# A change to a kernel

A Trainium2 kernel in raw Bass. Each change is traced through the code before it is run; then its result is given, and at the end why.

## The inputs

From the reference program:

~~~python
D_MODEL = 1024
BATCH = 1
SEQ = 256
DEPTH = 1
MEM_LEN = 256
ATT_HEADS = 8
ATT_HEAD_DIM = 64
ATT_WIDTH = ATT_HEADS * ATT_HEAD_DIM
MOBA_BLOCK = 256
MOBA_TOPK = 3
QUERY_CHUNK = 32
REL_BUCKETS = 32
REL_MAX_DIST = 128
CONV_WIDTH = D_MODEL // 2
CONV_K = 3
XATT_HEADS = 4
XATT_HEAD_DIM = 128
XATT_WIDTH = XATT_HEADS * XATT_HEAD_DIM
N_BRANCH = 3
N_EXPERTS = 32
TOP_K = 4
D_EXPERT = D_MODEL
SWIGLU_LIMIT = 7.0
SWIGLU_ALPHA = 1.702
ROUTE_BLOCK = 128
EPS = 1e-5
NEG = -1e30
IN_COLS = 3 * ATT_WIDTH + 3 * CONV_WIDTH + XATT_WIDTH + N_BRANCH * D_MODEL
kernel_name = "hybrid_moba_shortconv_xattn_moe"
_drawn_inputs = setup_inputs
def setup_inputs(seed: int = 0) -> dict:
    key = jax.random.key(seed)
    ks = jax.random.split(key, 24)
    f32 = jnp.float32
    L = DEPTH
    def nrm(k, shape, fan_in):
        return jax.random.normal(k, shape, f32) * (fan_in ** -0.5)
    def gain(k, shape):
        return 1.0 + 0.05 * jax.random.normal(k, shape, f32)
    return {
        "x": jax.random.normal(ks[0], (BATCH, SEQ, D_MODEL), f32),
        "mem": jax.random.normal(ks[1], (BATCH, MEM_LEN, D_MODEL), f32),
        "rel_bias": 0.3 * jax.random.normal(ks[2], (REL_BUCKETS, ATT_HEADS), f32),
        "norm_mix_g": gain(ks[3], (L, D_MODEL)),
        "w_in": nrm(ks[4], (L, D_MODEL, IN_COLS), D_MODEL),
        "b_gate": 0.1 * jax.random.normal(ks[5], (L, N_BRANCH, D_MODEL), f32),
        "conv_w": nrm(ks[6], (L, CONV_K, CONV_WIDTH), CONV_K),
        "norm_mem_g": gain(ks[7], (L, D_MODEL)),
        "w_mem_kv": nrm(ks[8], (L, D_MODEL, 2 * XATT_WIDTH), D_MODEL),
        "w_br_att": nrm(ks[9], (L, ATT_WIDTH, D_MODEL), ATT_WIDTH),
        "w_br_conv": nrm(ks[10], (L, CONV_WIDTH, D_MODEL), CONV_WIDTH),
        "w_br_xatt": nrm(ks[11], (L, XATT_WIDTH, D_MODEL), XATT_WIDTH),
        "w_out": nrm(ks[12], (L, D_MODEL, D_MODEL), D_MODEL),
        "norm_ffn_g": gain(ks[13], (L, D_MODEL)),
        "w_router": nrm(ks[14], (L, D_MODEL, N_EXPERTS), D_MODEL),
        "b_router": 0.01 * jax.random.normal(ks[15], (L, N_EXPERTS), f32),
        "w_gu": nrm(ks[16], (L, N_EXPERTS, D_MODEL, 2 * D_EXPERT), D_MODEL),
        "b_gu": 0.01 * jax.random.normal(ks[17], (L, N_EXPERTS, 2 * D_EXPERT), f32),
        "w_down": nrm(ks[18], (L, N_EXPERTS, D_EXPERT, D_MODEL), D_EXPERT),
        "b_down": 0.01 * jax.random.normal(ks[19], (L, N_EXPERTS, D_MODEL), f32),
        "norm_final_g": gain(ks[20], (D_MODEL,)),
    }
def setup_inputs(seed=0):
    import zlib
    import numpy as np
    out = dict(_drawn_inputs(seed))
    spreads = {}
    factors = {'norm_mem_g': 3.748, 'b_router': 3.136, 'b_gu': 8.0, 'b_down': 8.0}
    for name, (base, spread) in spreads.items():
        noise = np.random.default_rng([zlib.crc32(name.encode()), seed]).standard_normal(out[name].shape)
        drawn = base * np.exp(spread * noise) if base else spread * noise
        out[name] = __import__('jax').numpy.asarray(drawn.astype(out[name].dtype))
    for name, factor in factors.items():
        out[name] = (out[name] * factor).astype(out[name].dtype)
    return out
~~~

## The kernel

This version passes the check below. Parts that the changes do not touch are left out, as marked.

~~~python
import concourse.bass as bass
from concourse import mybir
import numpy as np
import math
from contextlib import ExitStack
P = 128
D = 1024
S = 256
M = 256
ATT_H, ATT_D = 8, 64
X_H, X_D = 4, 128
CONV = 512
E = 32
TOPK = 4
BUCKETS = 32
MAX_DIST = 128
EPS = 1e-5
NEG = -1e30
LIMIT = 7.0
ALPHA = 1.702
F = D
KC = D // P
TT = S // P
SLOTS = 64
PASSES = S // SLOTS
STEPS = PASSES * E
TOEP = 3 * P - 1
RING = 16
PIECE = 2048
DRING = 4
QA, KA, VA, CB, CC, CU, QX, GL = 0, 512, 1024, 1536, 2048, 2560, 3072, 3584
PROJ = ([("w_mem_kv", 256 * j) for j in (2, 3, 0, 1)]
        + [("w_in", col + 256 * j) for col in (QA, KA, VA, CC, CU, QX, CB) for j in range(2)])
BRANCHES = [(1, "w_br_conv"), (0, "w_br_att"), (2, "w_br_xatt")]
GROUPS = [(b, w, half) for b, w in BRANCHES for half in range(2)]
N_PROJ = len(PROJ)
FIRST_HEAD = N_PROJ - ATT_H
N_MIX = N_PROJ + 3 * len(GROUPS) + 4
FIRST_CONV = PROJ.index(("w_in", CU))
HEADS = ATT_H + X_H
MIX_RING = 8
LAST_PIECE_SLOT = 12
def merged_tile(n):
    return GROUPS[n // 2][2] * 4 + (n % 2) * 2
def mixer_slot(p):
    return LAST_PIECE_SLOT if p == N_MIX - 1 else (p + 1 - (N_MIX - MIX_RING)) % MIX_RING
def mixer_loads(p):
    return sum(mixer_slot(q) == mixer_slot(p) for q in range(p + 1))
def loads_before(slot):
    return sum(mixer_slot(q) == slot for q in range(N_MIX))
C_ID, C_TRI, C_SLOT, C_HALF, C_PICK = 0, P, 2 * P, 3 * P, 4 * P
C_KEPT = C_PICK + STEPS + 1
def shape_constants():
# ... lines 54 to 57 left out
    c[:, C_SLOT:C_SLOT + P] = np.tile(np.arange(1, SLOTS + 1), 2)[None]
# ... lines 59 to 72 left out
def trunk_layer(nc, a, out, scratch):
    ctx = ExitStack()
    with ctx:
        build(nc, a, out, scratch, ctx)
def build(nc, a, out, scratch, ctx):
# ... lines 78 to 81 left out
    ALU = mybir.AluOpType
    ACT = mybir.ActivationFunctionType
    AX = mybir.AxisListType
    def sb(name, shape, dt=fp32):
        return nc.alloc_sbuf_tensor(name, shape, dt)
    at_of = {}
    def region(name, shape):
        tensor = sb(name, shape)
        at_of[name] = nc.sbuf_base - 4 * math.prod(shape[1:])
        return tensor
    def rounded(name, shape, where, at):
        return nc.alloc_sbuf_tensor_at(name, shape, fp32r, offset=at_of[where] + 4 * at)
    ring = region("ring", [P, RING, PIECE])
    dring = region("dring", [P, DRING, PIECE])
# ... lines 96 to 105 left out
                                   offset=at_of["region_r"] + 4 * 5384)
    cols = sb("cols", [P, 60])
    zero = sb("zero", [P, 2])
    stats = sb("stats", [P, 3, HEADS, 2])
    norm = sb("norm", [P, 4, 8])
    more_i32 = sb("more_i32", [1, 1], i32)
    ident = consts[:, C_ID:C_ID + P]
    before = consts[:, C_TRI:C_TRI + P]
    slot_no = consts[:, C_SLOT:C_SLOT + P]
    half_of = consts[:, C_HALF:C_HALF + P]
    pick = consts[:, C_PICK:C_KEPT]
    g_mix, g_mem, g_ffn = cols[:, 0:8], cols[:, 8:16], cols[:, 16:24]
    b_gate = cols[:, 24:48]
    conv_w = cols[:, 48:60]
    top, negtop, sums = stats[:, 0], stats[:, 1], stats[:, 2]
    w_high = [rounded(f"w_high{n}", [P, PIECE], "ring", (13 + n) * PIECE) for n in range(3)]
    w_low = [rounded(f"w_low{n}", [P, PIECE], "ring", n * PIECE) for n in range(LAST_PIECE_SLOT + 1)]
    hT = dring[:, 0, :].rearrange("p (c t) -> p c t", c=KC)
    hT_low = rounded("hT_low", [P, KC, S], "dring", 0)
    hT_high = rounded("hT_high", [P, KC, S], "dring", PIECE)
    memT = dring[:, 2, :].rearrange("p (c t) -> p c t", c=KC)
    memT_low = rounded("memT_low", [P, KC, M], "dring", 2 * PIECE)
    memT_high = rounded("memT_high", [P, KC, M], "dring", 3 * PIECE)
    qk = dring[:, 2, :].rearrange("p (c t) -> p c t", c=8)
    y_att_high = rounded("y_att_high", [P, 4, S], "dring", 2 * PIECE)
    y_att_low = rounded("y_att_low", [P, 4, S], "dring", 2 * PIECE + 1024)
    merged = dring[:, 3, :].rearrange("p (c t) -> p c t", c=KC)
    merged_low = rounded("merged_low", [P, KC, S], "dring", 3 * PIECE)
    merged_high = rounded("merged_high", [P, KC, S], "region_r", 0)
    mem_nat = region_x[:, :].rearrange("p (t d) -> p t d", t=TT)
    qx = region_x[:, 0:1024].rearrange("p (c t) -> p c t", c=X_H)
    kx = region_x[:, 1024:2048].rearrange("p (c t) -> p c t", c=X_H)
    y_x_high = rounded("y_x_high", [P, X_H, S], "region_x", 0)
    y_x_low = rounded("y_x_low", [P, X_H, S], "region_x", 1024)
    x2 = mem_nat
    x_nat = region_h[:, :].rearrange("p (t d) -> p t d", t=TT)
    probs = [region_h[:, 512 * n:512 * n + 512] for n in range(2)]
    probsT = [region_h[:, 1024 + 512 * n:1024 + 512 * n + 512] for n in range(2)]
    x_again = x_nat
# ... lines 145 to 149 left out
    bias = region_r[:, 0:2048].rearrange("p (h k) -> p h k", h=ATT_H)[:, :, ::-1]
# ... lines 151 to 156 left out
    sig = [region_r[:, 5128 + 512 * n:5640 + 512 * n] for n in range(2)]
# ... lines 158 to 193 left out
    bank = [nc.alloc_psum_tensor(f"bank{n}", [P, 512], fp32) for n in range(8)]
    acc = [bank[0:2], bank[2:4]]
    gate_ps, lin_ps, tr_ps, y_ps = bank[4], bank[5], bank[6], bank[7]
    def sem(name):
        return ctx.enter_context(nc.semaphore(name))
# ... lines 199 to 209 left out
    pieces_used, downs_used = sem("pieces_used"), sem("downs_used")
# ... lines 211 to 220 left out
    conv_high, conv_parts, y_att_high_ready = sem("conv_high"), sem("conv_parts"), sem("y_att_high_ready")
    merged_high_ready, merged_parts = sem("merged_high_ready"), sem("merged_parts")
    x_rstd_ready = sem("x_rstd_ready")
    cols_sb, dist_sb, mean_done, normed = sem("cols_sb"), sem("dist_sb"), sem("mean_done"), sem("normed")
    proj_sb, att_scores_read, top_ready = sem("proj_sb"), sem("att_scores_read"), sem("top_ready")
    probs_ready, merged_sb, x2_sb, h2_sb = sem("probs_ready"), sem("merged_sb"), sem("x2_sb"), sem("h2_sb")
    x2T_sb, logit_parts_sb, w_rt_ready, counting_ready = sem("x2T_sb"), sem("logit_parts_sb"), sem("w_rt_ready"), sem("counting_ready")
    h2_scale_ready, place_ready = sem("h2_scale_ready"), sem("place_ready")
    best_ready, mask_sb, weights_sb, wexpT_sb = sem("best_ready"), sem("mask_sb"), sem("weights_sb"), sem("wexpT_sb")
    passes_ready = sem("passes_ready")
    gat_ready, sca_ready, sel_ready, xg_sb = sem("gat_ready"), sem("sca_ready"), sem("sel_ready"), sem("xg_sb")
    g_ready, up_read, hid_half, hid_ready = sem("g_ready"), sem("up_read"), sem("hid_half"), sem("hid_ready")
    scaT_sb, y_ready = sem("scaT_sb"), sem("y_ready")
    fin_sb, gained_out, dve_step = sem("fin_sb"), sem("gained_out"), sem("dve_step")
    last_half_squared = sem("last_half_squared")
    last_slot_in, y_first_half, scale_ready, scaled = sem("last_slot_in"), sem("y_first_half"), sem("scale_ready"), sem("scaled")
    x2T_copied = sem("x2T_copied")
    sq_done, root_done, exp_done, probsT_sb = sem("sq_done"), sem("root_done"), sem("exp_done"), sem("probsT_sb")
    y_att_sb, gates_sb, router_exp = sem("y_att_sb"), sem("gates_sb"), sem("router_exp")
    sig_ready, hidT_sb, w_slot_ready, y_high = sem("sig_ready"), sem("hidT_sb"), sem("w_slot_ready"), sem("y_high")
    block = ctx.enter_context(nc.Block())
    @block.sync
    def _(sp):
        def mixer_piece(p, src, chunks):
            if p >= MIX_RING:
                sp.wait_ge(pieces_used, p - MIX_RING + 1)
            q = mixer_slot(p)
            sp.dma_start(ring[:, q, :].rearrange("p (c n) -> p c n", c=chunks), src).then_inc(piece_in[q], 16)
        def up_chunks(expert, slot, c, n):
            m, k = c // 4, c % 4
            sp.dma_start(ring[:, slot:slot + n, :].rearrange("p k n -> p (k n)"),
                         a["w_gu"][0, bass.ds(expert, 1), m * 512:(m + 1) * 512, :]
                         .rearrange("e (p k) n -> p (e k n)", k=4)[:, k * PIECE:(k + n) * PIECE]).then_inc(piece_in[slot], 16)
        sp.dma_start(consts[:, 0:P], a["consts"][:, 0:P]).then_inc(ident_in, 16)
        first = ring[:, mixer_slot(0), :].rearrange("p (c n) -> p c n", c=KC)
        first_src = a["w_mem_kv"][0, :, PROJ[0][1]:PROJ[0][1] + 256].rearrange("(c p) n -> p c n", p=P)
        for t in range(TT):
# ... lines 258 to 284 left out
        def expert_up(expert, slot0, uses, n=4):
            for c in range(0, KC, n):
                sp.wait_ge(pieces_used, uses + c + n - 1)
                up_chunks(expert, slot0 + c, c, n)
        def down_slots(expert, j, n):
            m, k = j // 2, j % 2
            sp.dma_start(dring[:, j:j + n, :].rearrange("p k n -> p (k n)"),
                         a["w_down"][0, bass.ds(expert, 1), m * 512:(m + 1) * 512, :]
                         .rearrange("e (p k) n -> p (e k n)", k=4)[:, k * PIECE:(k + n) * PIECE]).then_inc(down_in[j], 16)
        def expert_down(expert, uses, n=2):
            for j in range(0, DRING, n):
                sp.wait_ge(downs_used, uses + j + n - 1)
                down_slots(expert, j, n)
        sp.wait_ge(pieces_used, N_PROJ + 12)
        down_slots(0, 2, 1)
        for c in range(0, KC, 2):
            sp.wait_ge(pieces_used, N_MIX - MIX_RING + 1 + c)
            up_chunks(1, c, c, 2)
            if c == 2:
                down_slots(0, 0, 1)
                down_slots(0, 1, 1)
        up_chunks(0, 14, 6, 2)
        sp.wait_ge(pieces_used, N_MIX)
        up_chunks(0, 12, 4, 2)
        down_slots(0, 3, 1)
        sp.wait_ge(passes_ready, 1)
        more = sp.value_load(more_i32[0:1, 0:1], min_val=0, max_val=PASSES - 1)
        for expert, slot0 in ((2, 8), (3, 0)):
            for c in range(KC):
                sp.wait_ge(pieces_used, N_MIX + (expert - 2) * KC + c + 1)
                up_chunks(expert, slot0 + c, c, 1)
        expert_down(1, 1)
        for c, n in ((0, 1), (1, 1), (2, 1), (3, 1), (4, 2), (6, 2)):
            sp.wait_ge(pieces_used, N_MIX - RING + 33 + c + n - 1)
            up_chunks(4, 8 + c, c, n)
        expert_down(2, 5)
# ... lines 321 to 328 left out
        def half_up(expert, h):
            sp.wait_ge(pieces_used, ups + expert * KC + 4 * h + 3)
            up_chunks(expert, 8 * (1 - expert % 2) + 4 * h, 4 * h, 4)
        for expert in range(E - 10, E - 5):
# ... lines 333 to 340 left out
        expert_up(E - 2, 8, ups + (E - 2) * KC, 2)
        sp.wait_ge(pieces_used, more * (KC * E) + (KC * (E - 2) + N_MIX))
        sp.dma_start(b_down, a["b_down"][0]).then_inc(b_down_in, 16)
        expert_down(E - 3, downs + (E - 3) * DRING)
        for c, n in ((0, 2), (2, 2), (4, 2), (6, 1), (7, 1)):
            sp.wait_ge(pieces_used, ups + (E - 1) * KC + c + n - 1)
            up_chunks(E - 1, c, c, n)
        expert_down(E - 2, downs + (E - 2) * DRING, 1)
# ... lines 349 to 353 left out
        for k, landed in ((2, down_in[DRING - 1]), (3, last_slot_in)):
            sp.dma_start(dring[:, DRING - 1, (k - 2) * D:(k - 1) * D], last_rows[:, k, :]).then_inc(landed, 16)
        sp.dma_start(gain_out, a["norm_final_g"].unsqueeze(0).broadcast_to([P, D])).then_inc(final_gain_in, 16)
        for half in range(2):
# ... lines 358 to 363 left out
    def _(pool):
        pool.wait_ge(dist_sb, 1)
        pool.dma_start(scratch[:, 0:TOEP], bias_of_dist).then_inc(scratch_out, 16)
        pool.wait_ge(scratch_out, 16)
        pool.dma_start(region_r[:, 0:2048].rearrange("p (h k) -> p h k", h=ATT_H), bass.AP(scratch.tensor, 0, [[1, P], [384, ATT_H], [1, 2 * P]])).then_inc(bias_in, 16)
        pool.wait_ge(conv_parts, 2)
        pool.dma_start(b_gu, a["b_gu"]).then_inc(b_gu_in, 16)
        pool.wait_ge(merged_sb, 2 * len(GROUPS))
        pool.dma_start(w_rt, a["w_router"][0].rearrange("(c p) e -> p c e", p=P)).then_inc(router_in, 16)
        pool.dma_start(b_rt, a["b_router"].broadcast_to([P, E])).then_inc(router_in, 16)
        pool.dma_start(g_fours.rearrange("p (m k) -> p m k", k=4),
                       bass.AP(a["rows"].tensor, 16 * P, [[4, P], [512, 2], [1, 4]])).then_inc(g_fours_in, 16)
    @block.scalar
    def _(act):
# ... lines 378 to 381 left out
        def square_sums(src, into, n, t):
            act.activation(into[:, t, :], src[:, t, :], ACT.Square, accum_out=norm[:, n, t:t + 1]).then_inc(sq_done, 1)
        def root(n):
            act.wait_ge(mean_done, n + 2)
            act.activation(norm[:, n, 4:6], norm[:, n, 2:4], ACT.Sqrt).then_inc(root_done, 1)
        def w_high_part(p):
            if p >= N_MIX:
                return
            q = mixer_slot(p)
            act.wait_ge(piece_in[q], 16 * mixer_loads(p))
            if p >= 3:
                act.wait_ge(pieces_used, p - 2)
            act.activation(w_high[p % 3][:, :], ring[:, q, :], ACT.Copy).then_inc(w_high_ready, 1)
        def act_high_part(u, src, dst):
            act.wait_ge(gained, u + 1)
            t, half = u % 4 // 2, u % 2
            cut = (slice(None), slice(4 * half, 4 * half + 4), slice(t * P, (t + 1) * P))
            act.activation(dst[cut], src[cut], ACT.Copy).then_inc(act_high, 1)
        def w_high_half_part(half, ready):
            cut = slice(half * 1024, half * 1024 + 1024)
            act.activation(w_high[0][:, cut], ring[:, mixer_slot(0), cut], ACT.Copy).then_inc(ready, 1)
# ... lines 403 to 436 left out
        def probsT_copy(hh):
            act.wait_ge(probsT_done, hh + 1)
            n = 384 if hh < ATT_H else 512
            act.activation(probsT[hh % 2][:, 0:n], bank[4][:, 0:n], ACT.Copy).then_inc(probsT_sb, 1)
        def pv_high(hh):
            if hh < ATT_H and hh % 2 == 0:
                return
            u, dst = ((hh // 2, y_att_high[:, hh // 2, :]) if hh < ATT_H else
                      (hh - ATT_H // 2, y_x_high[:, hh - ATT_H, :]))
            act.wait_ge(pv_done, u + 1)
            act.activation(dst, bank[5][:, 0:256], ACT.Copy).then_inc(y_att_high_ready, 1)
        def heads(j):
            if 0 <= j - 3 < ATT_H:
                pv_high(j - 3)
            if 0 <= j - 2 < HEADS:
                probsT_copy(j - 2)
            if ATT_H <= j - 3 < HEADS:
                pv_high(j - 3)
            if 0 <= j < HEADS:
                exp(j)
        for p in range(N_PROJ):
            if p == 2:
                for u in range(4):
                    act_high_part(4 + u, hT, hT_high)
            if p:
                w_high_part(p + 3)
            if PROJ[p][0] == "w_in" and CB <= PROJ[p][1] < CC:
                k = (PROJ[p][1] - CB) // P
                act.wait_ge(proj_sb, p + 1)
                act.activation(y_conv_high[:, k:k + 2, :], y_conv[:, k:k + 2, :], ACT.Copy).then_inc(conv_high, 1)
            heads(p - FIRST_HEAD)
        def sigmoid(n):
            b, _, half = GROUPS[n // 2]
            act.wait_ge(pieces_used, N_PROJ + 3 * (n // 2) + n % 2 + 1)
            if n >= 2:
                act.wait_ge(merged_sb, n - 1)
            for k in range(2):
                tile = b * 8 + half * 4 + (n % 2) * 2 + k
                last = act.activation(sig[n % 2][:, k * 256:k * 256 + 256], bank[n % 2][:, k * 256:k * 256 + 256],
                                      ACT.Sigmoid, bias=b_gate[:, tile:tile + 1])
            last.then_inc(gates_sb, 1)
        def merged_high_part(n):
            if n < 8:
                return
            tile = merged_tile(n)
            act.wait_ge(merged_sb, n + 1)
            act.activation(merged_high[:, tile:tile + 2, :], merged[:, tile:tile + 2, :], ACT.Copy)\
                .then_inc(merged_high_ready, 1)
        for g in range(len(GROUPS)):
            p = N_PROJ + 3 * g
            sigmoid(2 * g)
            w_high_part(p + 3)
            heads(ATT_H + 2 * g)
            sigmoid(2 * g + 1)
            w_high_part(p + 4)
            heads(ATT_H + 2 * g + 1)
            merged_high_part(2 * g)
            w_high_part(p + 5)
# ... lines 495 to 522 left out
        def sigmoid_of(s):
            act.wait_ge(g_ready, s + 1)
            act.activation(sg, g_sb, ACT.Sigmoid, scale=ALPHA).then_inc(sig_ready, 1)
        def hidden(s):
            act.wait_ge(hidT_done, s + 1)
            act.activation(hidT, tr_ps[:, :], ACT.Copy).then_inc(hidT_sb, 1)
        def slots(s, ps):
            act.wait_ge(scaT_done, s + 1)
            act.wait_ge(y_ready, s + 1)
            act.activation(unused, ps[:, 0:TT * P], ACT.Copy, accum_out=w_slot).then_inc(w_slot_ready, 1)
        def weighted_high(s, ps):
            act.wait_ge(downs_used, (s + 1) * DRING)
            act.wait_ge(w_slot_ready, s + 1)
            act.activation(y_parts[0:64, 0:512], ps[0:64, :], ACT.Copy, scale=w_slot[0:64, :]).then_inc(y_high, 1)
            act.activation(y_parts[64:128, 512:1024], ps[64:128, :], ACT.Copy, scale=w_slot[64:128, :])\
                .then_inc(y_high, 1)
        def one_expert(s):
            hidden(s)
            slots(s, y_ps)
            sigmoid_of(s + 1)
            weighted_high(s, y_ps)
# ... lines 544 to 578 left out
    def _(dve):
        steps = [0]
        def link(ins):
            steps[0] += 1
            ins.then_inc(dve_step, 1)
            dve.wait_ge(dve_step, steps[0])
# ... lines 585 to 588 left out
        def rstd(n):
            if n:
                dve.wait_ge(sq_done, TT * n)
            dve.tensor_scalar(norm[:, n, 2:4], norm[:, n, 0:2], 1.0 / D, EPS, ALU.mult, ALU.add).then_inc(mean_done, 1)
            dve.wait_ge(root_done, n + 1)
            ins = dve.reciprocal(norm[:, n, 6:8], norm[:, n, 4:6])
# ... lines 595 to 601 left out
        def with_gain(ps, gain, dst, half, t, done):
            g4 = gain[:, 4 * half:4 * half + 4].unsqueeze(2).broadcast_to([P, 4, P])
            dve.tensor_tensor(dst[:, 4 * half:4 * half + 4, t * P:(t + 1) * P],
                              ps[:, :].rearrange("p (c t) -> p c t", c=4), g4, ALU.mult).then_inc(done, 1)
        dve.wait_ge(cols_done, 1)
        dve.tensor_copy(cols[:, :], bank[2][:, 0:60]).then_inc(cols_sb, 1)
        def act_low_part(u, src, high, low):
            dve.wait_ge(act_high, u + 1)
            t, half = u % 4 // 2, u % 2
            cut = (slice(None), slice(4 * half, 4 * half + 4), slice(t * P, (t + 1) * P))
            dve.tensor_tensor(low[cut], src[cut], high[cut].bitcast(fp32), ALU.subtract).then_inc(hT_parts, 1)
        def w_low_part(p):
            if p >= N_MIX:
                return
            q = mixer_slot(p)
            dve.wait_ge(w_high_ready, p + 1)
            dve.tensor_tensor(w_low[q][:, :], ring[:, q, :], w_high[p % 3][:, :].bitcast(fp32), ALU.subtract)\
                .then_inc(w_low_ready, 1)
        def first_gain(u):
            dve.wait_ge(hT_done, u + 1)
            with_gain(bank[4 + u], g_mem, memT, u % 2, u // 2, gained)
        def w_low_half_part(half, high, low):
            cut = slice(half * 1024, half * 1024 + 1024)
            dve.wait_ge(high, 1)
            dve.tensor_tensor(w_low[mixer_slot(0)][:, cut], ring[:, mixer_slot(0), cut], w_high[0][:, cut].bitcast(fp32),
                              ALU.subtract).then_inc(low, 1)
# ... lines 628 to 638 left out
        for half, (high, low) in enumerate(((second_high_half, second_low_half), (w_high_ready, w_low_ready))):
            cut = slice(half * 1024, half * 1024 + 1024)
            dve.wait_ge(high, half + 1)
            dve.tensor_tensor(w_low[mixer_slot(1)][:, cut], ring[:, mixer_slot(1), cut], w_high[1][:, cut].bitcast(fp32),
                              ALU.subtract).then_inc(low, 1)
        for t in range(TT):
            dve.wait_ge(mem_in[t], 16)
# ... lines 646 to 648 left out
        def projection(u):
            dve.wait_ge(pieces_used, u + 1)
            ps = bank[u % 2][:, :].rearrange("p (k t) -> p k t", k=2)
            name, col = PROJ[u]
# ... lines 653 to 671 left out
            elif col >= CU:
                k = (col - CU) // P
                dve.wait_ge(proj_sb, u - 1)
                ins = dve.tensor_tensor(z[:, k:k + 2, 2:], ps, z[:, k:k + 2, 2:], ALU.mult)
            elif col >= CC:
                k = (col - CC) // P
                ins = dve.tensor_copy(z[:, k:k + 2, 2:], ps)
            else:
                k = (col - CB) // P
                ins = dve.tensor_tensor(y_conv[:, k:k + 2, :], ps, y_conv[:, k:k + 2, :], ALU.mult)
            ins.then_inc(proj_sb, 1)
            if name == "w_in" and col >= CU:
                dve.wait_ge(proj_sb, u + 1)
                c = u - FIRST_CONV
                link(dve.tensor_scalar(y_conv[:, c, :], z[:, c, 0:S], conv_w[:, c:c + 1], None, ALU.mult))
# ... lines 687 to 690 left out
        def head_top(hh):
            dve.wait_ge(scores_done, hh + 1)
            ps, pr = bank[2 + hh % 2], probs[hh % 2]
            if hh < ATT_H:
                if hh == 0:
                    dve.wait_ge(bias_in, 16)
                if hh >= 2:
                    dve.wait_ge(probsT_done, hh - 1)
                dve.scalar_tensor_tensor(pr[:, 0:256], ps[:, 0:256], ATT_D ** -0.5, bias[:, hh, :], ALU.mult, ALU.add)
                dve.scalar_tensor_tensor(pr[:, 256:384], ps[:, 256:384], ATT_D ** -0.5, bias[:, hh, 128:256],
                                         ALU.mult, ALU.add).then_inc(att_scores_read, 1)
                dve.wait_ge(att_scores_read, hh + 1)
                dve.tensor_reduce(top[:, hh, 0:1], pr[:, 0:256], AX.X, ALU.max)
                link(dve.tensor_reduce(top[:, hh, 1:2], pr[:, 256:384], AX.X, ALU.max))
                scale = 1.0
            else:
                link(dve.tensor_reduce(top[:, hh, :], ps[:, :].rearrange("p (t k) -> p t k", t=TT), AX.X, ALU.max))
                scale = X_D ** -0.5
            dve.tensor_scalar(negtop[:, hh, :], top[:, hh, :], -scale, None, ALU.mult).then_inc(top_ready, 1)
        def head_norm(hh):
            dve.wait_ge(exp_done, hh + 1)
            link(dve.reciprocal(top[:, hh, :], sums[:, hh, :]))
            pr = probs[hh % 2]
            cuts = (slice(0, 256), slice(256, 384 if hh < ATT_H else 512))
            for n, cut in enumerate(cuts):
                last = dve.tensor_scalar(pr[:, cut], pr[:, cut], top[:, hh, n:n + 1], None, ALU.mult)
            last.then_inc(probs_ready, 1)
        def pv_low(hh):
            if hh < ATT_H and hh % 2 == 0:
                return
            u = hh // 2 if hh < ATT_H else hh - ATT_H // 2
            high, low, k = (y_att_high, y_att_low, hh // 2) if hh < ATT_H else (y_x_high, y_x_low, hh - ATT_H)
            dve.wait_ge(y_att_high_ready, u + 1)
            dve.tensor_tensor(low[:, k, :], bank[5][:, 0:256], high[:, k, :].bitcast(fp32), ALU.subtract)\
                .then_inc(y_att_sb, 1)
        def heads_before(j):
            if 0 <= j - 4 < HEADS:
                pv_low(j - 4)
            if 0 <= j - 1 < HEADS:
                head_norm(j - 1)
        def conv_low(k):
            dve.wait_ge(conv_high, k // 2 + 1)
            dve.tensor_tensor(y_conv_low[:, k:k + 2, :], y_conv[:, k:k + 2, :],
                              y_conv_high[:, k:k + 2, :].bitcast(fp32), ALU.subtract).then_inc(conv_parts, 1)
# ... lines 735 to 737 left out
        for t in range(TT):
            dve.tensor_scalar(rstd_diag[:, t, :], ident, norm[:, 0, 6 + t:7 + t], None, ALU.mult).then_inc(diag_ready, 1)
        rstd(1)
        dve.wait_ge(x_rstd_ready, 1)
        for t in range(TT):
            dve.tensor_scalar(x_nat[:, t, :], x_nat[:, t, :], norm[:, 1, 6 + t:7 + t], None, ALU.mult).then_inc(normed, 1)
        dve.wait_ge(dist_done, 1)
        dve.tensor_copy(bias_of_dist, bank[3][0:ATT_H, 0:TOEP]).then_inc(dist_sb, 1)
        for p in range(N_PROJ):
            heads_before(p - FIRST_HEAD)
            if p:
                projection(p)
            if p >= FIRST_HEAD:
                head_top(p - FIRST_HEAD)
            if p == 2:
                for u in range(4):
                    dve.wait_ge(hT_done, 4 + u + 1)
                    with_gain(bank[4 + u], g_mix, hT, u % 2, u // 2, gained)
                    if u:
                        act_low_part(4 + u - 1, hT, hT_high, hT_low)
                act_low_part(7, hT, hT_high, hT_low)
            w_low_part(p + 3)
            if p == N_PROJ - 1:
                conv_low(0)
        def combine(n):
            g = n // 2
            tile = merged_tile(n)
            dst = merged[:, tile:tile + 2, :].rearrange("p c t -> p (c t)")
            dve.wait_ge(gates_sb, n + 1)
            if n % 2:
                dve.wait_ge(pieces_used, N_PROJ + 3 * g + 3)
            else:
                dve.wait_ge(branch_done, g + 1)
            if g < 2:
                dve.tensor_tensor(dst, bank[6 + n % 2][:, :], sig[n % 2], ALU.mult).then_inc(merged_sb, 1)
            else:
                link(dve.tensor_tensor(sig[n % 2], bank[6 + n % 2][:, :], sig[n % 2], ALU.mult))
                dve.wait_ge(merged_sb, n)
                dve.tensor_tensor(dst, dst, sig[n % 2], ALU.add).then_inc(merged_sb, 1)
        def merged_low_part(n):
            if n < 8:
                return
            tile = merged_tile(n)
            dve.wait_ge(merged_high_ready, n - 7)
            dve.tensor_tensor(merged_low[:, tile:tile + 2, :], merged[:, tile:tile + 2, :],
                              merged_high[:, tile:tile + 2, :].bitcast(fp32), ALU.subtract).then_inc(merged_parts, 1)
        heads_before(ATT_H)
        for g in range(len(GROUPS)):
            p = N_PROJ + 3 * g
            for u in range(2):
                j = ATT_H + 2 * g + u
                if j < HEADS:
                    head_top(j)
                if u == 0:
                    w_low_part(p + 3)
                heads_before(j + 1)
                if u == 0:
                    if g == 0:
                        conv_low(2)
                    w_low_part(p + 4)
                    combine(2 * g)
            merged_low_part(2 * g)
            combine(2 * g + 1)
            w_low_part(p + 5)
            merged_low_part(2 * g + 1)
        w_low_part(N_MIX - 1)
        dve.wait_ge(b_gu_in, 16)
        dve.tensor_copy(b_parts[0:64, :], b_gu[0:64, :])
        link(dve.tensor_copy(y_parts[64:128, :], b_gu[64:128, :]))
        link(dve.tensor_tensor(b_parts[64:128, :], b_gu[64:128, :], y_parts[64:128, :].bitcast(fp32), ALU.subtract))
        dve.wait_ge(router_in, 32)
        dve.tensor_tensor(w_rt, w_rt, g_ffn.unsqueeze(2).broadcast_to([P, KC, E]), ALU.mult).then_inc(w_rt_ready, 1)
        dve.wait_ge(consts_in, 16)
        dve.tensor_copy(counting[:, 0, :], before).then_inc(counting_ready, 1)
        def bias_selector(s):
            dve.tensor_scalar(sel[:, :], half_of, pick[:, bass.ds(s, 1)], None, ALU.mult).then_inc(sel_ready, 1)
        bias_selector(0)
        link(dve.memset(zero[:, :], 0.0))
# ... lines 816 to 820 left out
        for t in range(TT):
            for half in range(2):
                if 2 * t + half < 3:
                    dve.wait_ge(mixed_done, 2 * t + half + 1)
                else:
                    dve.wait_ge(pieces_used, N_MIX)
                cut = slice(half * 512, half * 512 + 512)
                dve.tensor_tensor(x2[:, t, cut], bank[2 + 2 * t + half][:, :], x_again[:, t, cut], ALU.add).then_inc(x2_sb, 1)
        for u in range(2):
            dve.wait_ge(x2T_done, u + 3)
# ... lines 831 to 846 left out
        dve.tensor_tensor(mask[:, :, :], others, logit, ALU.not_equal).then_inc(mask_sb, 1)
        dve.tensor_scalar(small[:, 0:2], best[:, :, 0], -1.0, None, ALU.mult).then_inc(best_ready, 1)
        dve.wait_ge(mask_sb, 1)
        dve.wait_ge(rank_done, 1)
        dve.scalar_tensor_tensor(place[:, :, 0:E], bank[7][:, 0:TT * E].rearrange("p (t e) -> p t e", t=TT), 1.0,
                                 mask[:, :, :], ALU.add, ALU.mult).then_inc(place_ready, 1)
        dve.wait_ge(place_ready, 1)
        def gather_matrices(s):
            dve.tensor_tensor(gat.rearrange("p t (k s) -> p t k s", k=2),
                              slot_no[:, 0:SLOTS].unsqueeze(1).unsqueeze(1).broadcast_to([P, TT, 2, SLOTS]),
                              place[:, :, bass.ds(s, 2)].unsqueeze(3).broadcast_to([P, TT, 2, SLOTS]),
                              ALU.is_equal).then_inc(gat_ready, 1)
        def gathered_half(ps, n, half):
            dve.tensor_tensor(xg[n][:, 4 * half:4 * half + 4, :], ps[:, :].rearrange("p (c s) -> p c s", c=4),
                              g_fours[:, 4 * half:4 * half + 4].unsqueeze(2).broadcast_to([P, 4, 2 * SLOTS]), ALU.mult)\
                .then_inc(xg_sb, 1)
        def scatter_matrix(s):
            for t in range(TT):
                last = dve.tensor_scalar(sca[:, t, :], slot_no, place[:, t, bass.ds(s, 1)], wexp[:, t, bass.ds(s, 1)],
                                         ALU.is_equal, ALU.mult)
            last.then_inc(sca_ready, 1)
# ... lines 868 to 874 left out
        def first_quarter(n):
            if n % 2:
                dve.wait_ge(gathered, n // 2 + 1)
            else:
                dve.wait_ge(first_gathered, n // 2 + 1)
            dve.tensor_tensor(xg[0][:, 2 * n:2 * n + 2, :],
                              (tr_ps, y_ps)[n % 2][:, 0:2 * P].rearrange("p (c s) -> p c s", c=2),
                              g_fours[:, 2 * n:2 * n + 2].unsqueeze(2).broadcast_to([P, 2, 2 * SLOTS]), ALU.mult)\
                .then_inc(xg_sb if n % 2 else first_xg_sb, 1)
# ... lines 884 to 897 left out
        last = dve.memset(place[:, :, STEPS:], -1.0)
# ... lines 899 to 903 left out
        def activations(s):
            dve.wait_ge(pieces_used, (s + 1) * KC + N_MIX)
            dve.tensor_scalar(g_sb, gate_ps[:, :], LIMIT, None, ALU.min).then_inc(g_ready, 1)
            dve.tensor_scalar(hid, lin_ps[:, :], LIMIT, -LIMIT, ALU.min, ALU.max).then_inc(up_read, 1)
            dve.wait_ge(g_ready, s + 1)
            dve.wait_ge(up_read, s + 2)
            dve.scalar_tensor_tensor(hid, hid, 1.0, g_sb, ALU.add, ALU.mult).then_inc(hid_half, 1)
            dve.wait_ge(hid_half, s + 1)
            dve.wait_ge(sig_ready, s + 1)
            dve.tensor_tensor(hid_by_row, hid_fours, sg_fours, ALU.mult).then_inc(hid_ready, 1)
        def transposed_slots(s, u, ps):
            dve.wait_ge(w_slot_ready, s + 1)
            dve.tensor_scalar(scaT[u % 2][:, :, :].rearrange("p t s -> p (t s)"), ps[:, 0:TT * P], 0.0, None,
                              ALU.not_equal).then_inc(scaT_sb, 1)
        def weighted_low(s, ps):
            dve.wait_ge(downs_used, (s + 1) * DRING)
            dve.wait_ge(y_high, s * 2 + 1)
            dve.scalar_tensor_tensor(y_parts[64:128, 0:512], ps[0:64, :], w_slot[0:64, :],
                                     y_parts[0:64, 0:512].bitcast(fp32), ALU.mult, ALU.subtract)\
                .then_inc(y_first_half, 1)
            dve.wait_ge(y_high, s * 2 + 2)
            dve.scalar_tensor_tensor(y_parts[0:64, 512:1024], ps[64:128, :], w_slot[64:128, :],
                                     y_parts[64:128, 512:1024].bitcast(fp32), ALU.mult, ALU.subtract)\
                .then_inc(y_ready, 1)
# ... lines 928 to 975 left out
    def _(pe):
        mm, transpose = pe.matmul, pe.transpose
        def parts(p, chunks, whole=True):
            if whole:
                pe.wait_ge(w_low_ready, p + 1)
            return [w.rearrange("p (c n) -> p c n", c=chunks) for w in (w_high[p % 3][:, :], w_low[mixer_slot(p)][:, :])]
        def product(dst, lhsT, rhs, at_l, at_r, first, last):
            for n, (l, r) in enumerate(((0, 0), (0, 1), (1, 0))):
                ins = mm(dst, lhsT[l][at_l], rhs[r][at_r], start=first and n == 0, stop=last and n == 2)
            return ins
        def transposed(src, u, out_bank, done):
            t, half = u // 2, u % 2
            for c in range(4):
                last = transpose(out_bank[:, c * P:(c + 1) * P], src[:, t, (4 * half + c) * P:(4 * half + c + 1) * P], ident)
            last.then_inc(done, 1)
# ... lines 991 to 1002 left out
        def first_projection():
            high, low = [w.rearrange("p (c n) -> p c n", c=KC) for w in (w_high[0][:, :], w_low[mixer_slot(0)][:, :])]
            for k in range(2):
                dst, cut = bank[0][:, k * 256:k * 256 + 256], slice(k * P, k * P + P)
                for half in range(2):
# ... lines 1008 to 1018 left out
                    for c in cs:
                        last = mm(dst, memT_high[:, c, cut], low[:, c, :], start=False, stop=(c == KC - 1))
            last.then_inc(pieces_used, 1)
        def projection(u):
            if u >= 2:
                pe.wait_ge(proj_sb, u - 1)
            if u == 1:
                pe.wait_ge(second_low_half, 1)
# ... lines 1027 to 1030 left out
            for k in range(2):
                dst, cut = bank[u % 2][:, k * 256:k * 256 + 256], slice(k * P, k * P + P)
                for c in range(KC):
# ... lines 1034 to 1037 left out
                    last = product(dst, lhsT, rhs, narrow, wide, c == 0, c == KC - 1)
            last.then_inc(pieces_used, 1)
        def scores_of_two(u):
            if u:
                pe.wait_ge(att_scores_read, 2 * u)
            else:
                pe.wait_ge(proj_sb, FIRST_HEAD)
            two = [(bank[2 + n], qk[64 * n:64 * n + 64, u, :], qk[64 * n:64 * n + 64, 4 + u, :]) for n in range(2)]
            for dst, q, k in two:
                mm(dst[:, 0:256], q[:, P:2 * P], k, start=True, stop=True)
            for dst, q, k in two:
                mm(dst[:, 256:384], q[:, 0:P], k[:, 0:P], start=True, stop=True).then_inc(scores_done, 1)
        def scores(hh):
            if hh < ATT_H + 2:
                pe.wait_ge(att_scores_read, hh - 1)
            else:
                pe.wait_ge(exp_done, hh - 1)
            for t in range(TT):
                last = mm(bank[2 + hh % 2][:, t * 256:t * 256 + 256], qx[:, hh - ATT_H, t * P:(t + 1) * P],
                          kx[:, hh - ATT_H, :], start=True, stop=True)
            last.then_inc(scores_done, 1)
        def probs_transposed(hh):
            pe.wait_ge(probs_ready, hh + 1)
            if hh:
                pe.wait_ge(probsT_sb, hh)
            pr, dst = probs[hh % 2], bank[4]
            moves = ([(0, 256), (128, 0), (256, 128)] if hh < ATT_H else
                     [(k * 256 + t * P, t * 256 + k * P) for k in range(2) for t in range(TT)])
            for to, at in moves:
                last = transpose(dst[:, to:to + P], pr[:, at:at + P], ident)
            last.then_inc(probsT_done, 1)
        def values_of_two(u):
            pe.wait_ge(probsT_sb, 2 * u + 2)
            if u:
                pe.wait_ge(y_att_sb, u)
            for at, wide, k in ((0, 256, 0), (P, P, 1)):
                for n in range(2):
                    hh = 2 * u + n
                    last = mm(bank[5][64 * n:64 * n + 64, at:256], v_att[:, k, 64 * hh:64 * hh + 64],
                              probsT[n][:, 256 * k:256 * k + wide], start=(k == 0), stop=(k == 1))
            last.then_inc(pv_done, 1)
        def values(hh):
            x = hh - ATT_H
            pe.wait_ge(probsT_sb, hh + 1)
            pe.wait_ge(y_att_sb, hh - ATT_H // 2)
            for k in range(2):
                last = mm(bank[5][:, 0:256], vx[:, k, x * P:(x + 1) * P], probsT[hh % 2][:, k * 256:k * 256 + 256],
                          start=(k == 0), stop=(k == 1))
            last.then_inc(pv_done, 1)
        def heads(j):
            if 0 <= j < ATT_H:
                if j % 2 == 0:
                    scores_of_two(j // 2)
            elif ATT_H <= j < HEADS:
                scores(j)
            if 4 <= j < ATT_H + 4 and j % 2 == 0:
                values_of_two((j - 4) // 2)
            if 0 <= j - 2 < HEADS:
                probs_transposed(j - 2)
            if ATT_H <= j - 3 < HEADS:
                values(j - 3)
        first_projection()
        pe.wait_ge(table_in, 16)
        mm(bank[3][0:ATT_H, 0:TOEP], table, hot, start=True, stop=True).then_inc(dist_done, 1)
        for p in range(N_PROJ):
            if p == 4:
                pe.wait_ge(hT_parts, 8)
            if p:
                projection(p)
            if p == 2:
                pe.wait_ge(cols_sb, 1)
                pe.wait_ge(diag_ready, TT)
                mm(bank[2][:, 0:256], all_ones, rstd_diag.rearrange("p t m -> p (t m)"), start=True, stop=True)\
                    .then_inc(rstd_row_done, 1)
                pe.wait_ge(gained, 4)
                for u in range(4):
                    pe.wait_ge(normed, u // 2 + 1)
                    transposed(x_nat, u, bank[4 + u], hT_done)
            heads(p - FIRST_HEAD)
        def gate_logits(n):
            w = parts(N_PROJ + 3 * (n // 2) + n % 2, KC)
            if n < 2:
                pe.wait_ge(proj_sb, N_PROJ - 1 + n)
            else:
                pe.wait_ge(gates_sb, n - 1)
            for k in range(2):
                for c in range(KC):
                    last = product(bank[n % 2][:, k * 256:k * 256 + 256], w, (hT_high, hT_low),
                                   (slice(None), c, slice(k * P, (k + 1) * P)), (slice(None), c, slice(0, S)),
                                   c == 0, c == KC - 1)
            last.then_inc(pieces_used, 1)
        def branch(g, second):
            b = GROUPS[g][0]
            w = parts(N_PROJ + 3 * g + 2, 4)
            y = {1: (y_conv_high, y_conv_low), 0: (y_att_high, y_att_low), 2: (y_x_high, y_x_low)}[b]
            if b == 1:
                pe.wait_ge(conv_parts, 2)
            else:
                pe.wait_ge(y_att_sb, ATT_H // 2 + (X_H if b == 2 else 0))
            if g:
                pe.wait_ge(merged_sb, 2 * g - 1 + second)
            for k in range(2):
                at = (2 * second + k) * P
                for c in range(4):
                    last = product(bank[6 + second][:, k * 256:k * 256 + 256], w, y,
                                   (slice(None), c, slice(at, at + P)), (slice(None), c, slice(0, S)), c == 0, c == 3)
            last.then_inc(pieces_used if second else branch_done, 1)
        for g in range(len(GROUPS)):
            gate_logits(2 * g)
# ... lines 1147 to 1154 left out
        for j in range(4):
# ... lines 1156 to 1160 left out
            for n, (k, t, half) in enumerate(order):
# ... lines 1162 to 1165 left out
                if j == 3 and n in (1, 3, 5):
                    last.then_inc(mixed_done, 1)
            last.then_inc(pieces_used, 1)
        def scatter(n, t, stop):
            for half in range(2):
                last = mm(acc[t][half][:, :], scaT[n][:, t, :], y_parts[:, half * 512:half * 512 + 512], start=False, stop=stop)
            return last
        def logit_parts_of(t):
            pe.wait_ge(x2T_sb if t else x2T_copied, 2)
            for c in range(KC):
                at = 32 * (c % 4)
                last = mm(bank[6 + t][at:at + 32, 0:P], w_rt[:, c, :], x2T[:, c, t * P:(t + 1) * P],
                          start=(c < 4), stop=(c >= 4))
            last.then_inc(logit_parts_done, 1)
        pe.wait_ge(merged_sb, 12)
        pe.wait_ge(gates_sb, 12)
        for u in range(4):
            pe.wait_ge(x2_sb, u + 1)
# ... lines 1184 to 1192 left out
        def bias_rows(k):
            mm((gate_ps, lin_ps)[k][:, :], sel[:, :], b_parts[:, k * 512:k * 512 + 512], start=True, stop=False)
        def start_sum(t, half):
            mm(acc[t][half][:, :], ident, x2[:, t, half * 512:half * 512 + 512], start=True, stop=False)
# ... lines 1197 to 1205 left out
        mm(bank[7][:, 2 * E:3 * E], ones, mask[:, 0, :], start=True, stop=False)
        mm(bank[7][:, 2 * E:3 * E], ones, mask[:, 1, :], start=False, stop=True).then_inc(rank_done, 1)
        start_sum(0, 1)
        def gather(ps, half):
            for c in range(4):
                for t in range(TT):
                    at = (4 * half + c) * P
                    last = mm(ps[:, c * P:(c + 1) * P], h2[:, t, at:at + P], gat[:, t, :],
                              start=(t == 0), stop=(t == TT - 1))
            last.then_inc(gathered, 1)
        def gather_quarter(n):
            for c in range(2):
                for t in range(TT):
                    at = (2 * n + c) * P
                    last = mm((tr_ps, y_ps)[n % 2][:, c * P:(c + 1) * P], h2[:, t, at:at + P], gat[:, t, :],
                              start=(t == 0), stop=(t == TT - 1))
            last.then_inc(gathered if n % 2 else first_gathered, 1)
        def second_quarter():
            pe.wait_ge(passes_ready, 1)
            gather_quarter(1)
        def third_quarter():
            pe.wait_ge(h2_sb, 2 * TT)
            gather_quarter(2)
# ... lines 1229 to 1232 left out
        def begin(s):
            pe.wait_ge(up_read, s + 1)
            pe.wait_ge(sel_ready, s + 1)
            bias_rows(0)
            bias_rows(1)
        def up(i, u, last_one, between, first=False):
            s = i * 4 + u
            slot0 = 8 if u % 2 == 0 else 0
            for c in range(KC):
# ... lines 1242 to 1254 left out
                for k, ps in enumerate((gate_ps, lin_ps)):
                    for half in range(2):
                        last = mm(ps[64 * half:64 * half + 64, :], xg[u // 2][:, c, 64 * (u % 2):64 * (u % 2) + 64],
                                  ring[:, slot0 + c, k * F + half * 512:k * F + half * 512 + 512],
                                  start=False, stop=(c == KC - 1))
                last.then_inc(pieces_used, 1)
                if c in between:
                    between[c]()
        def hidden_transposed(s, halves):
            pe.wait_ge(hid_ready, s + 1)
            pe.wait_ge(xg_sb, s + halves)
            for c in range(4):
                last = transpose(tr_ps[:, c * P:(c + 1) * P], g_sb[:, c * P:(c + 1) * P], ident)
            last.then_inc(hidT_done, 1)
        def slots_transposed(s, ps):
            pe.wait_ge(sca_ready, s + 1)
            for t in range(TT):
                last = transpose(ps[:, t * P:(t + 1) * P], sca[:, t, :], ident)
            last.then_inc(scaT_done, 1)
        def scatter_of(s, n):
            pe.wait_ge(y_ready, s + 2)
            pe.wait_ge(scaT_sb, s + 2)
            for t in range(TT):
                scatter(n, t, False)
        def small_products(i, u, halves=3):
            s = i * 4 + u
            hidden_transposed(s, halves)
            pe.wait_ge(y_ready, s + 1)
            slots_transposed(s, y_ps)
            scatter_of(s - 1, (u + 1) % 2)
# ... lines 1285 to 1305 left out
        def next_half(i, u):
            if u % 2 == 0:
                pe.wait_ge(gat_ready, i * 2 + (u // 2 + 2))
            gather(tr_ps, u % 2)
# ... lines 1310 to 1312 left out
        def first_small_products():
            hidden_transposed(0, 2)
            pe.wait_ge(y_ready, 1)
            slots_transposed(0, y_ps)
        def next_first_half():
            pe.wait_ge(hidT_sb, 2)
            next_half(0, 0)
# ... lines 1320 to 1330 left out
        def one_expert(i, u):
            s = i * 4 + u
            nxt = (i, u + 1) if u < 3 else (i + 1, 0)
            up(*nxt, False, {2: lambda: small_products(i, u)})
            down(s, 0)
            begin(s + 2)
            next_half(*nxt)
# ... lines 1338 to 1370 left out
_INS = ["x", "mem", "rel_bias", "norm_mix_g", "w_in", "b_gate", "conv_w", "norm_mem_g", "w_mem_kv",
        "w_br_att", "w_br_conv", "w_br_xatt", "w_out", "norm_ffn_g", "w_router", "b_router",
        "w_gu", "b_gu", "w_down", "b_down", "norm_final_g"]
def kernel(**inputs):
# ... lines 1375 to 1388 left out
    for name, value in given.items():
        arrays[f"in_{name}_dram"] = value
        args[name] = nc.dram_tensor(f"in_{name}_dram", value.shape, _mybir.dt.from_np(value.dtype), kind="ExternalInput").ap()
    out = nc.dram_tensor("out_0_dram", (1, S, D), _mybir.dt.float32, kind="ExternalOutput").ap()
    scratch = nc.dram_tensor("bias_scratch", [ATT_H, 384], _mybir.dt.float32, kind="Internal").ap()
# ... lines 1394 to 1397 left out
~~~

## The check

Each version is built for the chip and then run in the instruction-level simulator with its race detector on. The run must end, and the outputs must be finite and agree with the reference within bounds. A version can fail by a data race, a semaphore race, a deadlock, NaN or inf, wrong values, a read of memory that it has not written, or a refusal by the build. The simulator fills memory that was never written with NaN and refuses most reads of bytes that still belong to an earlier tile.

## Change 1, to the kernel above

~~~diff
--- before.py
+++ after.py
@@ -123,6 +123,7 @@
     hT = dring[:, 0, :].rearrange("p (c t) -> p c t", c=KC)
     hT_low = rounded("hT_low", [P, KC, S], "dring", 0)
     hT_high = rounded("hT_high", [P, KC, S], "dring", PIECE)
+    hT_both = rounded("hT_both", [P, 2, KC, S], "dring", 0)
     memT = dring[:, 2, :].rearrange("p (c t) -> p c t", c=KC)
     memT_low = rounded("memT_low", [P, KC, M], "dring", 2 * PIECE)
     memT_high = rounded("memT_high", [P, KC, M], "dring", 3 * PIECE)
@@ -236,6 +237,7 @@
     last_slot_in, y_first_half, scale_ready, scaled = sem("last_slot_in"), sem("y_first_half"), sem("scale_ready"), sem("scaled")
     x2T_copied = sem("x2T_copied")
     sq_done, root_done, exp_done, probsT_sb = sem("sq_done"), sem("root_done"), sem("exp_done"), sem("probsT_sb")
+    gate_half_done, gate_summed = sem("gate_half_done"), sem("gate_summed")
     y_att_sb, gates_sb, router_exp = sem("y_att_sb"), sem("gates_sb"), sem("router_exp")
     sig_ready, hidT_sb, w_slot_ready, y_high = sem("sig_ready"), sem("hidT_sb"), sem("w_slot_ready"), sem("y_high")
     block = ctx.enter_context(nc.Block())
@@ -467,13 +469,11 @@
             heads(p - FIRST_HEAD)
         def sigmoid(n):
             b, _, half = GROUPS[n // 2]
-            act.wait_ge(pieces_used, N_PROJ + 3 * (n // 2) + n % 2 + 1)
-            if n >= 2:
-                act.wait_ge(merged_sb, n - 1)
+            act.wait_ge(gate_summed, 2 * n + 2)
             for k in range(2):
                 tile = b * 8 + half * 4 + (n % 2) * 2 + k
-                last = act.activation(sig[n % 2][:, k * 256:k * 256 + 256], bank[n % 2][:, k * 256:k * 256 + 256],
-                                      ACT.Sigmoid, bias=b_gate[:, tile:tile + 1])
+                cut = slice(k * 256, k * 256 + 256)
+                last = act.activation(sig[n % 2][:, cut], sig[n % 2][:, cut], ACT.Sigmoid, bias=b_gate[:, tile:tile + 1])
             last.then_inc(gates_sb, 1)
         def merged_high_part(n):
             if n < 8:
@@ -759,6 +759,16 @@
             w_low_part(p + 3)
             if p == N_PROJ - 1:
                 conv_low(0)
+        def gate_sum(n):
+            for k in range(2):
+                if k:
+                    dve.wait_ge(pieces_used, N_PROJ + 3 * (n // 2) + n % 2 + 1)
+                else:
+                    dve.wait_ge(gate_half_done, n + 1)
+                    if n >= 2:
+                        dve.wait_ge(merged_sb, n - 1)
+                dve.tensor_reduce(sig[n % 2][:, k * 256:k * 256 + 256],
+                                  bank[k][:, :].rearrange("p (h t) -> p t h", h=2), AX.X, ALU.add).then_inc(gate_summed, 1)
         def combine(n):
             g = n // 2
             tile = merged_tile(n)
@@ -786,6 +796,8 @@
             p = N_PROJ + 3 * g
             for u in range(2):
                 j = ATT_H + 2 * g + u
+                if u == 0:
+                    gate_sum(2 * g)
                 if j < HEADS:
                     head_top(j)
                 if u == 0:
@@ -794,6 +806,7 @@
                 if u == 0:
                     if g == 0:
                         conv_low(2)
+                    gate_sum(2 * g + 1)
                     w_low_part(p + 4)
                     combine(2 * g)
             merged_low_part(2 * g)
@@ -1116,16 +1129,20 @@
             heads(p - FIRST_HEAD)
         def gate_logits(n):
             w = parts(N_PROJ + 3 * (n // 2) + n % 2, KC)
-            if n < 2:
-                pe.wait_ge(proj_sb, N_PROJ - 1 + n)
-            else:
-                pe.wait_ge(gates_sb, n - 1)
             for k in range(2):
+                if n == 0:
+                    pe.wait_ge(proj_sb, N_PROJ - 1 + k)
+                else:
+                    pe.wait_ge(gate_summed, 2 * n - 1 + k)
+                cut = slice(k * P, (k + 1) * P)
                 for c in range(KC):
-                    last = product(bank[n % 2][:, k * 256:k * 256 + 256], w, (hT_high, hT_low),
-                                   (slice(None), c, slice(k * P, (k + 1) * P)), (slice(None), c, slice(0, S)),
-                                   c == 0, c == KC - 1)
-            last.then_inc(pieces_used, 1)
+                    order = ("both", "low") if c == 0 else ("low", "both")
+                    for part in order:
+                        if part == "both":
+                            last = mm(bank[k][:, :], w[0][:, c, cut], hT_both[:, :, c, :], start=(c == 0), stop=(c == KC - 1))
+                        else:
+                            last = mm(bank[k][:, 256:512], w[1][:, c, cut], hT_high[:, c, :], start=False, stop=False)
+                last.then_inc(pieces_used if k else gate_half_done, 1)
         def branch(g, second):
             b = GROUPS[g][0]
             w = parts(N_PROJ + 3 * g + 2, 4)
~~~

### Trace

1. Hunks in order.
 - `hT_both`: an fp32r name `[P, 2, KC, S]` over dring columns 0 to 4095.
 - Two semaphores, `gate_half_done` and `gate_summed`.
 - ACT `sigmoid`: waits on `gate_summed`, works in place in `sig[n % 2]`; the waits on `pieces_used` and `merged_sb` go, as does the read of banks 0 and 1.
 - DVE `gate_sum(n)`: two `tensor_reduce` from bank 0 and bank 1 into `sig[n % 2]`.
 - DVE loop: `gate_sum(2g)` ahead of `head_top`, `gate_sum(2g+1)` ahead of `w_low_part(p + 4)`.
 - PE `gate_logits`: tile k goes to `bank[k]`, 512 columns wide; waits move to `gate_summed`.

2. Operand of `hT_both`. `hT_low` starts at 0 and `hT_high` at PIECE = 2048, and KC*S = 2048, so index 0 is low and index 1 is high. Both are fp32r, written by `act_low_part` and `act_high_part`. `pe.wait_ge(hT_parts, 8)` at p == 4 covers all eight low parts, each after its high part through `act_high`. The bytes are thus written before gate 0. `hT_both[:, :, c, :]` is 2 by 256, step 2048: 512 moving columns, the limit the Trainium skill gives, and 2 KiB of fp32 output, one bank. No partition step enters. How the builder treats the new name and the 3-D operand against a flat destination is not printed.

3. Arithmetic. Columns 0:256 receive w_high*low; columns 256:512 receive w_high*high and w_low*high. Their sum is the three terms of the old `product`. Does the narrow matmul lose data? At c = 0 "both" has `start=True` and goes first, setting every column; "low" then adds. For c = 1 to 7 "low" precedes "both", all without start; at c = 7 `stop` falls on the full-width matmul. The Trainium skill's PSUM page says that a start clears its whole bank's bits; only one group is open in each bank, so nothing else is cleared.

4. Banks at the start. N_PROJ = 18. Projection 16 used bank 0 and 17 used bank 1. Gate 0 waits `proj_sb` 17 for k = 0 and 18 for k = 1, the counts that release those reads. For n = 1, k = 0 the wait is `gate_summed` 1, and k = 1 is 2. For n = 6 they are 11 and 12, the two sums of n = 5; for n = 11, 21 and 22. DVE reads bank 0 only after `gate_half_done` n+1, and bank 1 after `pieces_used`: 19 for n = 0, 20 for n = 1, 35 for n = 11. During the bank 0 read PE is on bank 1. No same-bank overlap remains.

5. Could `pieces_used` now mislead its waiters? It is still raised once for each gate piece, after k = 1. MATMULs complete in program order by the Trainium skill's tensor-engine page, so it covers k = 0 too. `w_high_part` has its own `pieces_used` wait. SP reloads dring slots 0 and 1 after `pieces_used` 40 - 8 + 1 + 2 = 35, the increment of gate 11, so `hT_both` is finished with.

6. `gate_sum` operands. The view "p t h" reads one PSUM tensor, reduces two elements, and writes 256 fp32 values in SBUF. One PSUM input is legal, and fp32 output raises no precision matter. Each `gate_summed` increment comes from DVE alone, each `gate_half_done` from PE alone.

7. `sig` reuse. `gate_sum(2)` waits `merged_sb` 1, raised by `combine(0)`, which had waited `gates_sb` 1, so ACT's in-place write and DVE's read are past. `gate_sum(11)` waits 10, from `combine(9)`. With g >= 2 the increment sits on the final add, after the linked product, so the in-place product is covered. ACT waits 2n+2: 2 for n = 0, 24 for n = 11, both halves summed. Within one activation each element is read and written at its own address.

8. First write of `sig[0]` now occurs on DVE, earlier than ACT's old write, at region_r 5128 to 5383, after half of gate 0. Is an older occupant still read? Another tensor is placed at 5384; its name and layout are left out. Earlier PE readers are finished, since gate 0's increment follows them in order. An ACT reader there cannot be judged from the printed lines.

9. Deadlock, g = 0. DVE reaches `gate_sum(0)` after `heads_before(8)`. PE's gate 0 needs `w_low_ready` 19 (done at p = 15) and `proj_sb` 18, both earlier on DVE. ACT `sigmoid(0)` then meets 2, `w_high_part(21)` runs, and DVE's `head_top(8)` and `w_low_part(21)` follow. `heads_before(9)` needs `pv_high(5)` and `exp(8)`, both in ACT's `heads(8)`, after `sigmoid(0)`. PE's call order in the group loop is partly left out; taking it as gate, heads, gate, heads, branch, as on ACT, `heads(8)` needs `y_att_sb` 2 and `probs_ready` 7, already given. Gate 1 needs `gate_summed` 1 and 2, given.

10. Next, `gate_sum(1)` gives 4, ACT leaves `sigmoid(1)` and makes piece 22, and only then does DVE wait in `w_low_part(22)`. The placement ahead of that call matters: after it, ACT and DVE would block each other. `combine(0)` needs `branch_done` 1, for which PE needs `conv_parts` 2, met by `conv_low(0)` and `conv_low(2)`.

11. Middle trip, g = 2: `gate_sum(4)` waits `merged_sb` 3, given. `heads_before(13)` needs `pv_high(9)` in ACT `heads(12)`, fed by PE `values(9)`, ahead of gate 5. Last trip, g = 5: `gate_sum(10)` waits 9, `gate_sum(11)` waits 10; both combines lie in g = 4. `merged_high_part(10)` needs `combine(10)`, which follows `gate_sum(11)` on DVE, so ACT's preceding `sigmoid(11)` is free. No cycle appears.

12. Removed PE wait on `gates_sb`. It protected bank reads by ACT, which no longer exist. Branch banks 6 and 7 keep their `merged_sb` waits. Later use of banks 0 and 1 keeps `pe.wait_ge(gates_sb, 12)`, which implies all 24 sums.

13. Weighing. No fault is found in printed lines. The riskiest new access is PE's rewrite of `bank[k]` on every gate, closed by `pe.wait_ge(gate_summed, 2 * n - 1 + k)`. What remains open is the unprinted region_r layout and the builder's acceptance of the aliased operand. The forecast is a pass.

Verdict before the run: it passes the check (chance of passing: 82 in 100).

### Result

The version read memory that it had not written, or went out of bounds.

~~~text
RuntimeError: Attempt to read data for sbuf tensor hT_both_72 (id: 42) accessed memory that's potentially conflicting with
  - hT_low_70 (line 93, 
~~~

## Trying a fix

The message, cut after `line 93,`, refuses a read through `hT_both_72`, id 42, of bytes held by `hT_low_70`; line 93 is the allocation inside `rounded`, which made `hT_low`. DVE's `act_low_part` writes dring columns 0 to 2047 as `hT_low`, and ACT's `act_high_part` writes 2048 to 4095 as `hT_high`. Nothing writes under the name `hT_both`. Gate 0's first matmul then reads `hT_both[:, :, c, :]`, two runs of 256 columns, one from each half. `hT_parts` 8 orders those writes, but the bytes still belong to `hT_low` and `hT_high`, under whose names they were written, not to a third allocation over the same bytes. The added `hT_both` line set this off. A repair must let one tensor own both halves, with writers and readers going through it. Cutting `hT_low` and `hT_high` out of `hT_both` does so at the allocation and keeps the wide matmul. No other name added by the change aliases memory.

~~~diff
--- before.py
+++ after.py
@@ -122,7 +122,6 @@
     w_low = [rounded(f"w_low{n}", [P, PIECE], "ring", n * PIECE) for n in range(LAST_PIECE_SLOT + 1)]
     hT = dring[:, 0, :].rearrange("p (c t) -> p c t", c=KC)
-    hT_low = rounded("hT_low", [P, KC, S], "dring", 0)
-    hT_high = rounded("hT_high", [P, KC, S], "dring", PIECE)
     hT_both = rounded("hT_both", [P, 2, KC, S], "dring", 0)
+    hT_low, hT_high = hT_both[:, 0], hT_both[:, 1]
     memT = dring[:, 2, :].rearrange("p (c t) -> p c t", c=KC)
     memT_low = rounded("memT_low", [P, KC, M], "dring", 2 * PIECE)
~~~

The views keep addresses, dtype and shape: index 0 starts at 0 and index 1 at 2048. Writers then fill `hT_both` itself, so the wide read finds its own bytes. `hT` is still read as dring while other cuts are overwritten, as before. No semaphore count or space total changes. The risks are a left-out use that needs a tensor rather than a view, and a fault in the wide matmul or in `gate_sum`, which this stop hid. A pass is likely. Chance of passing: 83 in 100.

The patched version passed the check.

The run confirms that the refused read is gone and that no second fault stood behind it; the patched version was not run on a chip. The patch only quiets the check: addresses, waits and arithmetic are those of the failing version. It gives up nothing of the change, neither the 512-column matmul nor `gate_sum`, and adds no order. One tensor over both halves is needed only for the wide matmul: two 256-column matmuls that read `hT_low` and `hT_high` under their own names would also avoid the refused read, so "must" was too strict. The printed lines show no further place to mend.

## Why change 1 failed

The deciding rule comes from the stated check, which "refuses most reads of bytes that still belong to an earlier tile": bytes belong to the tensor under whose name they were written. Before the change, `gate_logits` read `(hT_high, hT_low)` under the names that wrote them.

By the code, `pe.wait_ge(hT_parts, 8)` already orders every write before gate 0, so only the checker objects; the failing version was not run on a chip.

The trace in hindsight. Step 2 is where the trace fell short. "The bytes are thus written before gate 0" holds for addresses and order, but the step treated the name as irrelevant and left "the new name" to the builder as a matter not printed. The build accepted it; the objection was the simulator's, and the check's own text states the rule. Listing the writers by name would have shown it: the printed calls of `act_low_part` and `act_high_part` pass `hT_low` and `hT_high`, none passes `hT_both`, and `rounded` makes a separate tensor through `alloc_sbuf_tensor_at`.

Step 13 carried the gap on, calling the aliased operand open and still forecasting a pass. Its riskiest access should have been the `hT_both` read, not the bank rewrite.

The recounted numbers hold in step 4 (11 and 12 for n = 6), step 5 (35 at the reload of dring slots 0 and 1) and step 12 (24 sums). The pass of the patched version agrees with them.

To carry over. When a change allocates a new tensor over bytes that other named tensors fill, check that the bytes are written under the name that reads them; under this simulator correct addresses and waits are not enough, whereas slices of one tensor passed.
